# A change to a kernel

A Trainium2 kernel in Tile for eight cores. Each change is traced through the code before it is run; then its result is given, and at the end why.

## The inputs

From the reference program:

~~~python
D_MODEL = 1024
BATCH = 1
SEQ = 1024
DEPTH = 1
HEAD_DIM = 64
RWKV_HEADS = 16
RWKV_DIM = RWKV_HEADS * HEAD_DIM
DECAY_LORA = 64
AAA_LORA = 64
GATE_LORA = 160
GN_EPS = HEAD_DIM * 1e-5
RWKV_IN = 3 * RWKV_DIM + DECAY_LORA + AAA_LORA + GATE_LORA
DIL_GROUPS = ((128, 1), (512, 4), (2048, 16))
HEADS_PER_GROUP = 4
ATTN_HEADS = 3 * HEADS_PER_GROUP
ATTN_DIM = ATTN_HEADS * HEAD_DIM
ATTN_OUT_DIM = HEADS_PER_GROUP * HEAD_DIM
IN_SPLITS = (RWKV_DIM, RWKV_DIM, RWKV_DIM, DECAY_LORA, AAA_LORA, GATE_LORA,
             ATTN_DIM, ATTN_DIM, ATTN_DIM, D_MODEL, D_MODEL)
N_IN = RWKV_IN + 3 * ATTN_DIM + 2 * D_MODEL
MEM_LEN = 256
XATTN_HEADS = 4
XATTN_HEAD_DIM = D_MODEL // XATTN_HEADS
FFN_DIM = 4 * D_MODEL
NORM_EPS = 1e-6
kernel_name = 'hybrid_rwkv7_dilated_alibi_gated'
~~~

## The kernel

This version passes the check below. Parts that the changes do not touch are left out, as marked.

~~~python
import math
import numpy as np
import ml_dtypes
import concourse.bass as bass
from concourse import mybir
ALL = ("core_a", "core_b", "hbm")
BF = mybir.dt.bfloat16
F32 = mybir.dt.float32
F16 = mybir.dt.float16
A = mybir.AluOpType
AF = mybir.ActivationFunctionType
AX = mybir.AxisListType
ds = bass.ds
NEG = -1.0e30
CDEC = math.exp(-0.5)
def input_shard_spec():
    s = {n: (None, ALL) for n in ("w0", "a0", "k_k", "k_a", "gn_w", "gn_b")}
    s["r_k"] = (None, ALL, None)
    for n in ("w2", "a2", "g2"):
        s[n] = (None, None, ALL)
    return s
def _consts():
    I = np.eye(128, dtype=np.float32)
    i = np.arange(128)
    same = (i[:, None] // 64) == (i[None, :] // 64)
    lo = (i[None, :] % 64) < (i[:, None] % 64)
    MX = (same & lo).astype(np.float32)
    MXT = MX.T.copy()
    j64 = np.arange(64)
    Minc = ((i[:, None] % 64) <= j64[None, :]).astype(np.float32)
    ones = same.astype(np.float32)
    J = ones / 64.0
    C = I - J
    return np.concatenate([I, MX, MXT, Minc, ones, J, C], axis=1).astype(ml_dtypes.bfloat16)
def _bias():
    out = np.full((8, 128, 1280), NEG, np.float64)
    slope = 2.0 ** (-8.0 * (np.arange(12) + 1.0) / 12)
    i = np.arange(128)[:, None]
    for p in range(8):
        j, par = p // 2, p % 2
        c = np.arange(384)[None, :]
        st = 2 * i + par + 128 - c
        out[p, :, 0:384] = np.where((st >= 0) & (st <= 128), -slope[j] * st, NEG)
        df = 256 + i - c
        out[p, :, 384:768] = np.where((df >= 0) & (df % 2 == 0) & (df <= 256), -slope[4 + j] * 2 * df, NEG)
        c = np.arange(512)[None, :]
        df = 384 + i - c
        out[p, :, 768:1280] = np.where((df >= 0) & (df % 8 == 0), -slope[8 + j] * 2 * df, NEG)
    return out.astype(np.float32)
def kernel(tc, ins, outs):
    nc = tc.nc
    pe, dve, act, pool_e, sp = nc.tensor, nc.vector, nc.scalar, nc.gpsimd, nc.sync
    G8 = [list(range(8))]
    pid = sp.partition_id()
    hj = pid // 2
    pid_g = pool_e.partition_id()
    par_g = pid_g % 2
    cdram = nc.inline_tensor(_consts(), name="ktab_consts")
    bdram = nc.inline_tensor(_bias(), name="ktab_bias")
    w_in = ins["w_in"]
    const_cm = tc.sbuf_pool(name="const", bufs=1)
    const = const_cm.__enter__()
    wp_cm = tc.sbuf_pool(name="wpost", bufs=1)
    wp = wp_cm.__enter__()
# ... lines 65 to 67 left out
    early = early_cm.__enter__()
    sta_cm = tc.sbuf_pool(name="sta", bufs=1)
    sta = sta_cm.__enter__()
    cnt = [0]
    def T(pool, shape, dt=BF, tag=None, bufs=None):
        cnt[0] += 1
        nm = "t%d" % cnt[0]
        kw = {}
        if tag is not None:
            kw["tag"] = tag
        if bufs is not None:
            kw["bufs"] = bufs
        return pool.tile(shape, dt, name=nm, **kw)
    def ps(shape=(128, 512), dt=F32):
        return T(psum, list(shape), dt, tag="ps")
    def wslice(c0, n):
        return w_in[0, :, c0].rearrange("(k p) c -> p k c", p=128) if not isinstance(c0, int) else \
            w_in[0, :, c0:c0 + n].rearrange("(k p) c -> p k c", p=128)
    cst = T(const, [128, 832])
    act.dma_start(cst[:], cdram[:, :])
    ident = cst[:, 0:128]
    MX, MXT, Minc = cst[:, 128:256], cst[:, 256:384], cst[:, 384:448]
    onesbd, J64, Cmat = cst[:, 448:576], cst[:, 576:704], cst[:, 704:832]
    id16 = T(const, [128, 128], F16)
# ... lines 92 to 99 left out
    xr = ins["x"][0].rearrange("(t p) d -> p t d", p=128)
    xt = []
    for t2 in range(4):
        x_ = T(early, [128, 2, 1024], tag="xt", bufs=4)
        sp.dma_start(x_[:], xr[:, 2 * t2:2 * t2 + 2, :])
        xt.append(x_)
# ... lines 106 to 110 left out
    wrkv = T(sta, [128, 8, 384])
    for q in (1, 0, 2):
        sp.dma_start(wrkv[:, :, 128 * q:128 * q + 128], wslice(ds(pid * 128 + 1024 * q, 128), 128))
    wlora = T(sta, [128, 8, 288])
    sp.dma_start(wlora[:], wslice(3072, 288))
# ... lines 116 to 119 left out
    for w_ in (w2p, a2p, g2b):
# ... lines 121 to 125 left out
    wat = T(sta, [128, 8, 576])
# ... lines 127 to 129 left out
    biasT = T(early, [128, 1280], F32)
    sp.dma_start(biasT[:], bdram[ds(pid, 1), :, :].rearrange("a p c -> (a p) c"))
    x_my = T(const, [128, 1024])
    sp.dma_start(x_my[:], ins["x"][0, ds(pid * 128, 128), :])
    memt = T(sta, [128, 2, 1024], tag="f4", bufs=3)
    sp.dma_start(memt[:], ins["mem"][0].rearrange("(t p) d -> p t d", p=128))
    wkv = T(sta, [128, 8, 256])
    for q in range(2):
        sp.dma_start(wkv[:, :, 128 * q:128 * q + 128],
                     ins["xa_wkv"][0, :, ds(pid * 128 + 1024 * q, 128)].rearrange("(k p) c -> p k c", p=128))
    wg = []
    for q in range(4):
        w_ = T(wp, [128, 8, 512], tag="wr", bufs=4)
# ... lines 143 to 146 left out
    cols = T(const, [128, 45], F32)
    dve.tensor_copy(cols[:], pcol[:])
    colb = T(const, [128, 32])
    dve.tensor_copy(colb[:], pcol[:, 0:32])
    g_mix, g_x, g_mem, g_ffn = (colb[:, 8 * q:8 * q + 8] for q in range(4))
    c_w0, c_a0, c_kk, c_ka, c_gnw, c_gnb, c_rk = (cols[:, 32 + q:33 + q] for q in range(7))
    mu6 = cols[:, 39:45]
    omu = T(const, [128, 6], F32)
# ... lines 155 to 166 left out
    def sumsq(src, ss, eng, junk):
        if eng == "act":
            act.activation(junk[:], src, AF.Square, accum_out=ss)
        else:
            dve.tensor_tensor_reduce(junk[:], src, src, 1.0, 0.0, A.mult, A.add, ss)
    def rstd_of(ss, out, n=1024.0, eps=1e-6):
        act.activation(out, ss, AF.Ln, scale=1.0 / n, bias=epsc[:])
        act.activation(out, out, AF.Exp, scale=-0.5)
# ... lines 175 to 180 left out
    junk = T(const, [128, 1024], tag="junk", bufs=2)
    def to_T(xs, dst, gcol, eng="dve"):
        p_ = ps([128, 8, 128], F16)
        for k in range(8):
            pe.transpose(p_[:, k, :], xs[:, 128 * k:128 * k + 128], id16[:])
        dve.tensor_tensor(dst, p_[:], gcol.unsqueeze(2).to_broadcast([128, 8, 128]), A.mult)
    nT = T(sta, [128, 8, 1024], F16)
    for t2 in range(4):
        ss = T(const, [128, 2], F32, tag="ss", bufs=4)
        for u in range(2):
            jk = T(const, [128, 1024], tag="junk", bufs=2)
            sumsq(xt[t2][:, u, :], ss[:, u:u + 1], "act" , jk)
        rstd_of(ss[:], ss[:])
        for u in range(2):
            xs = T(sta, [128, 1024], F16, tag="xs", bufs=2)
            dve.tensor_scalar(xs[:], xt[t2][:, u, :], ss[:, u:u + 1], None, A.mult)
            t = 2 * t2 + u
            to_T(xs, nT[:, :, 128 * t:128 * t + 128], g_mix)
    def proj(w, c0, n, rhs, ntok=1024):
        out = []
        for hh in range(ntok // 512):
            p_ = ps()
            for k in range(8):
                pe.matmul(p_[0:n, :], lhsT=w[:, k, c0:c0 + n], rhs=rhs[:, k, 512 * hh:512 * hh + 512],
                          start=(k == 0), stop=(k == 7))
            out.append(p_)
        return out
    def shift(pp, q, out, n=128):
        m = mu6[0:n, q:q + 1]
        for hh in range(2):
            r_ = T(sta, [128, 512], F32, tag="shr", bufs=2)
            act.activation(r_[0:n, :], pp[hh][0:n, :], AF.Copy, scale=omu[0:n, q:q + 1])
            o = 512 * hh
            if hh == 0:
                dve.tensor_copy(out[0:n, 0:1], r_[0:n, 0:1])
            else:
                dve.scalar_tensor_tensor(out[0:n, 512:513], pp[0][0:n, 511:512], m, r_[0:n, 0:1], A.mult, A.add)
            dve.scalar_tensor_tensor(out[0:n, o + 1:o + 512], pp[hh][0:n, 0:511], m, r_[0:n, 1:512], A.mult, A.add)
    def E(shape=(128, 1024), dt=BF, tag=None, bufs=None):
        return T(early, list(shape), dt, tag=tag, bufs=bufs)
    def E2(shape=(128, 1024), dt=BF):
        return T(early, list(shape), dt, tag="e2", bufs=12)
    def SA(shape, dt=BF, tag=None, bufs=None):
        return T(sta, list(shape), dt, tag=tag, bufs=bufs)
    At_bd, Bt_bd, Kt_bd, Vt_bd = (E([128, 16, 128], d_, tag="xt", bufs=4) for d_ in (BF, BF, BF, F16))
    for b_ in (At_bd, Bt_bd, Kt_bd, Vt_bd):
        pool_e.memzero(b_[:])
# ... lines 228 to 230 left out
    pk = E2(dt=F16)
    shift(proj(wrkv, 128, 128, nT), 1, pk)
# ... lines 233 to 237 left out
    for hh in range(2):
        h5 = slice(512 * hh, 512 * hh + 512)
        p_ = ps()
# ... lines 241 to 246 left out
    lo1 = E2(dt=F16)
    shift(proj(wlora, 0, 128, nT), 3, lo1)
# ... lines 249 to 251 left out
    for hh in range(2):
        h5 = slice(512 * hh, 512 * hh + 512)
        p_ = ps()
        pe.matmul(p_[:], lhsT=w2p[:], rhs=lo1[:, h5], start=True, stop=True)
        act.activation(s_[:, h5], p_[:], AF.Tanh, scale=0.5, bias=hw0[:])
        p_ = ps()
# ... lines 258 to 262 left out
    P = SA([128, 16, 66])
# ... lines 264 to 266 left out
    Pinv = E2([128, 16, 64])
    act.activation(Pinv[:], cum3, AF.Exp, scale=0.5 * CDEC)
    Pc = E([128, 16], F32)
    act.activation(Pc[:], cum3[:, :, 63:64].rearrange("p c i -> p (c i)"), AF.Exp, scale=-0.5 * CDEC)
    def c3(t_):
        return t_[:].rearrange("p (c i) -> p c i", i=64)
    At = E2([128, 16, 64])
    dve.tensor_tensor(At[:], c3(kkn), P[:, :, 1:65], A.mult)
    nga = E2(dt=F16)
    dve.tensor_scalar(nga[:], ta[:], -0.5, -0.5, A.mult, A.add)
    dve.tensor_tensor(nga[:], nga[:], kkn[:], A.mult)
    kf = E2(dt=F16)
    dve.tensor_scalar(kf[:], ta[:], hka[:], ohka[:], A.mult, A.add)
    dve.tensor_tensor(kf[:], kf[:], pk[:], A.mult)
    for h in range(2):
        hp = slice(64 * h, 64 * h + 64)
        dve.tensor_copy(At_bd[hp, :, 64 * h:64 * h + 64], At[hp])
        dve.tensor_tensor(Bt_bd[hp, :, 64 * h:64 * h + 64], c3(nga)[hp], Pinv[hp], A.mult)
        dve.tensor_tensor(Kt_bd[hp, :, 64 * h:64 * h + 64], c3(kf)[hp], Pinv[hp], A.mult)
    pr = E2(dt=F16)
    shift(proj(wrkv, 0, 128, nT), 0, pr)
    Rt = E([128, 16, 64])
    dve.tensor_tensor(Rt[:], c3(pr), P[:, :, 2:66], A.mult)
    pv = E(dt=F16)
    shift(proj(wrkv, 256, 128, nT), 2, pv)
    for h in range(2):
        hp = slice(64 * h, 64 * h + 64)
        dve.tensor_copy(Vt_bd[hp, :, 64 * h:64 * h + 64], c3(pv)[hp])
# ... lines 295 to 297 left out
    lo2 = E2(dt=F16)
    pool_e.memzero(lo2[:])
    lo1g = E2(dt=F16)
    shift(proj(wlora, 128, 128, nT), 4, lo1g)
    shift(proj(wlora, 256, 32, nT), 5, lo2, 32)
# ... lines 303 to 308 left out
    for hh in range(2):
        h5 = slice(512 * hh, 512 * hh + 512)
        p_ = ps()
# ... lines 312 to 314 left out
        p_ = ps()
# ... lines 316 to 318 left out
    nTp = T(sta, [128, 8, 512], F16)
    nTv = nT[:].rearrange("p k (a two) -> p k a two", two=2)
    for k in range(8):
        pool_e.tensor_copy(nTp[:, k, :].unsqueeze(2), nTv[:, k, :, ds(par_g, 1)])
# ... lines 323 to 328 left out
    (pA,) = proj(wat, 0, 128, nTp, 512)
    act.activation(qz[0][0:64, :], pA[0:64, :], AF.Copy, scale=0.125)
    act.activation(qz[1][64:128, :], pA[64:128, :], AF.Copy, scale=0.125)
    (pD,) = proj(wat, 128, 128, nTp, 512)
    act.activation(k32[:], pD[:], AF.Copy)
    pE = proj(wat, 256, 128, nT)
    for hh in range(2):
# ... lines 336 to 340 left out
    pv1 = ps([128, 8, 64])
    for t in range(8):
        for k in range(8):
            pe.matmul(pv1[:, t, :], lhsT=nT[:, k, 128 * t:128 * t + 128], rhs=wat[:, k, 384:448], start=(k == 0), stop=(k == 7))
# ... lines 345 to 350 left out
    mnT = SA([128, 8, 256], F16, tag="f4", bufs=3)
    ssm = T(const, [128, 2], F32, tag="ss", bufs=4)
    for t in range(2):
        jk = T(const, [128, 1024], tag="junk", bufs=2)
        sumsq(memt[:, t, :], ssm[:, t:t + 1], "act", jk)
    rstd_of(ssm[:], ssm[:])
    for t in range(2):
        xs = T(sta, [128, 1024], F16, tag="xs", bufs=2)
        dve.tensor_scalar(xs[:], memt[:, t, :], ssm[:, t:t + 1], None, A.mult)
        to_T(xs, mnT[:, :, 128 * t:128 * t + 128], g_mem)
    kvm = T(const, [128, 512], F16)
    kva = T(const, [128, 8, 512], F16)
    p_ = ps()
# ... lines 364 to 370 left out
    with tc.collective(replica_groups=G8, shared_outs=[kva[:]], sems=1) as cc:
        (recv,) = cc.sems
        inc = cc.remote_dma_broadcast_einops(kva[:], kvm[:], remote_sem=recv, repeat="R p f -> S p R f")
        cc.wait_inc(recv, inc, acquire=[kva[:]])
    sta_cm.__exit__(None, None, None)
    stb_cm = tc.sbuf_pool(name="stb", bufs=1, reuse_waits="tile")
    stb = stb_cm.__enter__()
    def SB(shape, dt=BF, tag=None, bufs=None):
        return T(stb, list(shape), dt, tag=tag, bufs=bufs)
    def grp(lhs, rhs, c0, n=128):
        p_ = ps([128, 4, n])
        for u in range(4):
            pe.matmul(p_[:, u, :], lhsT=lhs(c0 + u, u), rhs=rhs(c0 + u, u), start=True, stop=True)
        return p_
    def bc(m, n):
        return m.unsqueeze(1).to_broadcast([128, 4, n])
    flip = [0]
    def copy_out(dst, src):
        flip[0] ^= 1
        if flip[0]:
            act.activation(dst, src, AF.Copy)
        else:
            dve.tensor_copy(dst, src)
    f_ = lambda t_: (lambda c, u: t_[:, c, :])
    g_ = lambda t_: (lambda c, u: t_[:, u, :])
    TT, Wb, Gb, M0T, QT, ARB, ARK, Btok, Ktok, Vtok = ([] for _ in range(10))
    for gi in range(4):
        c0 = 4 * gi
        XT = SB([128, 4, 128], tag="XT", bufs=8)
        X = SB([128, 4, 128], tag="X", bufs=8)
        dve.tensor_tensor(XT[:], grp(f_(Bt_bd), f_(At_bd), c0)[:], bc(MXT, 128), A.mult)
        dve.tensor_tensor(X[:], grp(f_(At_bd), f_(Bt_bd), c0)[:], bc(MX, 128), A.mult)
        tt = SB([128, 4, 128], tag="TT", bufs=8)
        dve.tensor_tensor(tt[:], XT[:], bc(ident, 128), A.add)
        TT.append([X, XT, tt])
    side = []
    for lev in range(5):
        for gi in range(4):
            X, XT, tt = TT[gi]
            px = grp(g_(XT), g_(X), 0)
            Xn = SB([128, 4, 128], tag="X", bufs=8)
            act.activation(Xn[:], px[:], AF.Copy)
            if lev < 4:
                pxt = grp(g_(X), g_(XT), 0)
                XTn = SB([128, 4, 128], tag="XT", bufs=8)
                copy_out(XTn[:], pxt[:])
            else:
                XTn = None
            pt = grp(g_(Xn), g_(tt), 0)
            ttn = SB([128, 4, 128], tag="TT", bufs=8)
            dve.tensor_tensor(ttn[:], pt[:], tt[:], A.add)
            TT[gi] = [Xn, XTn, ttn]
    for gi in range(4):
        c0 = 4 * gi
        AakT = SB([128, 4, 128], tag="AakT", bufs=2)
        dve.tensor_tensor(AakT[:], grp(f_(Kt_bd), f_(At_bd), c0)[:], bc(MXT, 128), A.mult)
        arb = SB([128, 4, 64], tag="arb", bufs=4)
        dve.tensor_tensor(arb[:], grp(f_(Bt_bd), f_(Rt), c0, 64)[:], bc(Minc, 64), A.mult)
        ark = SB([128, 4, 64], tag="ark", bufs=4)
        dve.tensor_tensor(ark[:], grp(f_(Kt_bd), f_(Rt), c0, 64)[:], bc(Minc, 64), A.mult)
        toks = []
        for src, tg in ((At_bd, "atok"), (Bt_bd, "btok"), (Kt_bd, "ktok"), (Vt_bd, "vtok")):
            dt_ = F16 if tg == "vtok" else BF
            p_ = ps([128, 4, 128], dt_)
            for u in range(4):
                pe.transpose(p_[:, u, :], src[:, c0 + u, :], id16[:] if dt_ is F16 else ident)
            d_ = SB([128, 4, 128], dt_, tag=tg, bufs=(2 if tg == "atok" else 4))
            copy_out(d_[:], p_[:])
            toks.append(d_)
        atok, btok, ktok, vtok = toks
        akv = SB([128, 4, 128], tag="akv", bufs=2)
        copy_out(akv[:], grp(g_(AakT), g_(vtok), 0)[:])
        tt = TT[gi][2]
        w_ = SB([128, 4, 128], tag="Wb", bufs=2)
        copy_out(w_[:], grp(g_(tt), g_(atok), 0)[:])
        gb = SB([128, 4, 128], tag="Gb", bufs=4)
        copy_out(gb[:], grp(g_(tt), g_(akv), 0)[:])
        m0 = SB([128, 4, 128], tag="M0T", bufs=4)
        dve.tensor_tensor(m0[:], grp(g_(w_), g_(btok), 0)[:], bc(ident, 128), A.add)
        qt = SB([128, 4, 64], tag="QT", bufs=4)
        dve.tensor_tensor(qt[:], grp(g_(w_), g_(arb), 0, 64)[:], Rt[:, c0:c0 + 4, :], A.add)
# ... lines 452 to 456 left out
    Sprev = None
    py = None
    for c in range(16):
        arb, ark, btok, ktok, vtok, gb, m0, qt = side[c // 4]
        u = c % 4
        if c < 15:
            pn = ps([128, 128])
            pe.matmul(pn[:], lhsT=btok[:, u, :], rhs=gb[:, u, :], start=True, stop=False)
            pe.matmul(pn[:], lhsT=ktok[:, u, :], rhs=vtok[:, u, :], start=False, stop=(Sprev is None))
            if Sprev is not None:
                pe.matmul(pn[:], lhsT=m0[:, u, :], rhs=Sprev[:], start=False, stop=True)
            Sn = SB([128, 128], tag="S", bufs=4)
# ... lines 469 to 471 left out
        y_ = py[:, c % 8, :]
        pe.matmul(y_, lhsT=gb[:, u, :], rhs=arb[:, u, :], start=True, stop=False)
        pe.matmul(y_, lhsT=vtok[:, u, :], rhs=ark[:, u, :], start=False, stop=(Sprev is None))
        if Sprev is not None:
            pe.matmul(y_, lhsT=Sprev[:], rhs=qt[:, u, :], start=False, stop=True)
        Sprev = Sn
# ... lines 478 to 481 left out
    for t in range(4):
# ... lines 483 to 488 left out
        S = SB([128, 1280], F32, tag="S1", bufs=1)
# ... lines 490 to 505 left out
        PT = SB([128, 10, 128], tag="PT", bufs=2)
# ... lines 507 to 523 left out
    with tc.collective(replica_groups=G8, shared_outs=[yAR[:]], sems=1) as cc:
        (recv,) = cc.sems
        inc = cc.remote_dma_broadcast_einops(yAR[:], yA[:], remote_sem=recv, rearrange="R p S f -> S p R f")
        cc.wait_inc(recv, inc, acquire=[yAR[:]])
    atT = T(const, [128, 4, 128])
    pool_e.tensor_copy(atT[:].rearrange("p j (i r) -> p j i r", r=2), yAR[:].rearrange("p (j r) i -> p j i r", r=2))
    nmT = E2([128, 8, 128], F16)
    ssx = T(const, [128, 2], F32, tag="ss", bufs=4)
    jk = T(const, [128, 1024], tag="junk", bufs=2)
    sumsq(x_my[:], ssx[:, 0:1], "act", jk)
    rstd_of(ssx[:, 0:1], ssx[:, 0:1])
    xsm = E2(dt=F16)
    dve.tensor_scalar(xsm[:], x_my[:], ssx[:, 0:1], None, A.mult)
    to_T(xsm, nmT[:], g_mix)
    tg = T(const, [128, 4, 512], F16)
    for q in range(4):
        p_ = ps()
        for k in range(8):
            pe.matmul(p_[:], lhsT=nmT[:, k, :], rhs=wg[q][:, k, :], start=(k == 0), stop=(k == 7))
        act.activation(tg[:, q, :], p_[:], AF.Tanh, scale=0.5)
    for hh in range(2):
# ... lines 545 to 560 left out
    with tc.collective(replica_groups=G8, shared_outs=[yR[:]], sems=1) as cc:
        (recv,) = cc.sems
        inc = cc.remote_dma_broadcast_einops(yR[:], yT[:], remote_sem=recv, rearrange="R p S f -> S p R f")
        cc.wait_inc(recv, inc, acquire=[yR[:]])
    def wmat(name, pool=None):
        r = []
        src = ins[name][0].rearrange("(k p) c -> p k c", p=128)
        for hh in range(2):
            w_ = T(pool or wp, [128, 4, 1024], tag="wr", bufs=4)
            sp.dma_start(w_[:], src[:, 4 * hh:4 * hh + 4, :])
            r.append(w_)
        return lambda k: r[k // 4][:, k % 4, :]
# ... lines 573 to 580 left out
    early_cm.__exit__(None, None, None)
    late_cm = tc.sbuf_pool(name="late", bufs=1, reuse_waits="tile")
    late = late_cm.__enter__()
    w_q = wmat("xa_wq", late)
    w_xo = wmat("xa_wo", late)
    w1 = []
    for f in range(8):
        w_ = T(late, [128, 8, 512], tag="w1", bufs=8)
# ... lines 589 to 592 left out
    for f in range(8):
        w_ = T(wp if f < 4 else late, [128, 4, 1024], tag="wr", bufs=4)
# ... lines 595 to 597 left out
    for hh in range(2):
# ... lines 599 to 611 left out
    def plain_T(src, dst):
        p_ = ps([128, 8, 128], F16)
        for k in range(8):
            pe.transpose(p_[:, k, :], src[:, 128 * k:128 * k + 128], id16[:])
        act.activation(dst, p_[:], AF.Copy)
    def tokmat(lT, w, nk):
        out = []
        for hh in range(2):
            p_ = ps()
            for k in range(nk):
                pe.matmul(p_[:], lhsT=lT[:, k, :], rhs=w(k)[:, 512 * hh:512 * hh + 512], start=(k == 0), stop=(k == nk - 1))
            out.append(p_)
        return out
    def norm_T(h, gcol):
        ss = T(late, [128, 2], F32, tag="ss", bufs=4)
        jk = T(late, [128, 1024], tag="junk", bufs=1)
        sumsq(h[:], ss[:, 0:1], "act", jk)
        rstd_of(ss[:, 0:1], ss[:, 0:1])
        xs = T(late, [128, 1024], F16, tag="act1", bufs=2)
        dve.tensor_scalar(xs[:], h[:], ss[:, 0:1], None, A.mult)
        xT = T(late, [128, 8, 128], F16, tag="actT", bufs=2)
        to_T(xs[:], xT[:], gcol)
        return xT
# ... lines 635 to 637 left out
    for hh, p_ in enumerate(tokmat(mT, w_o, 8)):
# ... lines 639 to 643 left out
        p_ = ps([128, 4, 128])
# ... lines 645 to 649 left out
    pm = T(late, [128, 4, 256], F16, tag="pm", bufs=1)
# ... lines 651 to 653 left out
        p_ = ps([128, 2, 256])
# ... lines 655 to 669 left out
        p_ = ps([128, 4, 128])
# ... lines 671 to 677 left out
    for hh, p_ in enumerate(tokmat(oT, w_xo, 8)):
# ... lines 679 to 683 left out
        p_ = ps([128, 4, 128])
# ... lines 685 to 687 left out
        r_ = T(late, [128, 4, 128], tag="relu", bufs=2)
# ... lines 689 to 692 left out
        for hh in range(2):
            pe.matmul(pf[hh][:], lhsT=uT[:, f, :], rhs=w2[f // 4][:, f % 4, 512 * hh:512 * hh + 512], start=(f == 0), stop=(f == 31))
    h3 = T(late, [128, 1024], F32, tag="h", bufs=2)
    for hh in range(2):
# ... lines 697 to 699 left out
    jk = T(late, [128, 1024], tag="junk", bufs=1)
# ... lines 701 to 704 left out
    for hh in range(2):
        h5 = slice(512 * hh, 512 * hh + 512)
        every = T(late, [128, 8, 512], tag="w1", bufs=8)
        with tc.collective(replica_groups=G8, shared_outs=[every[:]], sems=1) as cc:
# ... lines 709 to 717 left out
~~~

## The check

Each version is built for the chip and then run in the instruction-level simulator with its race detector on. The run must end, and the outputs must be finite and agree with the reference within bounds. A version can fail by a data race, a semaphore race, a deadlock, NaN or inf, wrong values, a read of memory that it has not written, or a refusal by the build. The simulator fills memory that was never written with NaN and refuses most reads of bytes that still belong to an earlier tile. Tile gives a tile its slot at its first write; tiles of one tag take their slots in the order in which the code first writes them, while other ready work may be reordered; a deadlock over slots is found when the kernel is built.

## Change 1, to the kernel above

~~~diff
--- before.py
+++ after.py
@@ -23,15 +23,16 @@
     I = np.eye(128, dtype=np.float32)
     i = np.arange(128)
     same = (i[:, None] // 64) == (i[None, :] // 64)
-    lo = (i[None, :] % 64) < (i[:, None] % 64)
-    MX = (same & lo).astype(np.float32)
-    MXT = MX.T.copy()
     j64 = np.arange(64)
-    Minc = ((i[:, None] % 64) <= j64[None, :]).astype(np.float32)
+    r = (i % 64)[:, None]
+    MX = (j64[None, :] < r).astype(np.float32)
+    MXT = (j64[None, :] > r).astype(np.float32)
+    Minc = (j64[None, :] >= r).astype(np.float32)
+    I64 = (j64[None, :] == r).astype(np.float32)
     ones = same.astype(np.float32)
     J = ones / 64.0
     C = I - J
-    return np.concatenate([I, MX, MXT, Minc, ones, J, C], axis=1).astype(ml_dtypes.bfloat16)
+    return np.concatenate([I, MX, MXT, Minc, I64, ones, J, C], axis=1).astype(ml_dtypes.bfloat16)
 def _bias():
     out = np.full((8, 128, 1280), NEG, np.float64)
     slope = 2.0 ** (-8.0 * (np.arange(12) + 1.0) / 12)
@@ -83,11 +84,13 @@
     def wslice(c0, n):
         return w_in[0, :, c0].rearrange("(k p) c -> p k c", p=128) if not isinstance(c0, int) else \
             w_in[0, :, c0:c0 + n].rearrange("(k p) c -> p k c", p=128)
-    cst = T(const, [128, 832])
+    x_my = T(const, [128, 1024])
+    sp.dma_start(x_my[:], ins["x"][0, ds(pid * 128, 128), :])
+    cst = T(const, [128, 768])
     act.dma_start(cst[:], cdram[:, :])
     ident = cst[:, 0:128]
-    MX, MXT, Minc = cst[:, 128:256], cst[:, 256:384], cst[:, 384:448]
-    onesbd, J64, Cmat = cst[:, 448:576], cst[:, 576:704], cst[:, 704:832]
+    MX, MXT, Minc, I64 = (cst[:, 128 + 64 * q:192 + 64 * q] for q in range(4))
+    onesbd, J64, Cmat = (cst[:, 384 + 128 * q:512 + 128 * q] for q in range(3))
     id16 = T(const, [128, 128], F16)
     dve.tensor_copy(id16[:], ident)
     rows = T(const, [45, 128])
@@ -97,12 +100,10 @@
     for q, n in enumerate(("w0", "a0", "k_k", "k_a", "gn_w", "gn_b")):
         pool_e.dma_start(rows[32 + q:33 + q, :], ins[n][:, :])
     pool_e.dma_start(rows[38:39, :], ins["r_k"][0, :, :].rearrange("h d -> (h d)").unsqueeze(0))
-    xr = ins["x"][0].rearrange("(t p) d -> p t d", p=128)
-    xt = []
-    for t2 in range(4):
-        x_ = T(early, [128, 2, 1024], tag="xt", bufs=4)
-        sp.dma_start(x_[:], xr[:, 2 * t2:2 * t2 + 2, :])
-        xt.append(x_)
+    wlora = T(sta, [128, 8, 288])
+    sp.dma_start(wlora[:], wslice(3072, 288))
+    memt = T(sta, [128, 2, 1024], tag="f4", bufs=3)
+    sp.dma_start(memt[:], ins["mem"][0].rearrange("(t p) d -> p t d", p=128))
     mu = ins["shift_mu"]
     for q in range(3):
         sp.dma_start(rows[39 + q:40 + q, :], mu[:, ds(pid * 128 + 1024 * q, 128)])
@@ -111,8 +112,10 @@
     wrkv = T(sta, [128, 8, 384])
     for q in (1, 0, 2):
         sp.dma_start(wrkv[:, :, 128 * q:128 * q + 128], wslice(ds(pid * 128 + 1024 * q, 128), 128))
-    wlora = T(sta, [128, 8, 288])
-    sp.dma_start(wlora[:], wslice(3072, 288))
+    wkv = T(sta, [128, 8, 256])
+    for q in range(2):
+        sp.dma_start(wkv[:, :, 128 * q:128 * q + 128],
+                     ins["xa_wkv"][0, :, ds(pid * 128 + 1024 * q, 128)].rearrange("(k p) c -> p k c", p=128))
     w2p = T(sta, [128, 128])
     a2p = T(sta, [128, 128])
     g2a = T(sta, [128, 128])
@@ -127,19 +130,9 @@
     Q0, K0, V0 = 3360, 3360 + 768, 3360 + 1536
     for slot, (base, g) in enumerate(((Q0, 0), (Q0, 1), (K0, 2), (K0, 1), (K0, 0), (Q0, 2), (V0, 0), (V0, 1), (V0, 2))):
         sp.dma_start(wat[:, :, 64 * slot:64 * slot + 64], wslice(ds(hj * 64 + base + 256 * g, 64), 64))
-    biasT = T(early, [128, 1280], F32)
-    sp.dma_start(biasT[:], bdram[ds(pid, 1), :, :].rearrange("a p c -> (a p) c"))
-    x_my = T(const, [128, 1024])
-    sp.dma_start(x_my[:], ins["x"][0, ds(pid * 128, 128), :])
-    memt = T(sta, [128, 2, 1024], tag="f4", bufs=3)
-    sp.dma_start(memt[:], ins["mem"][0].rearrange("(t p) d -> p t d", p=128))
-    wkv = T(sta, [128, 8, 256])
-    for q in range(2):
-        sp.dma_start(wkv[:, :, 128 * q:128 * q + 128],
-                     ins["xa_wkv"][0, :, ds(pid * 128 + 1024 * q, 128)].rearrange("(k p) c -> p k c", p=128))
     wg = []
     for q in range(4):
-        w_ = T(wp, [128, 8, 512], tag="wr", bufs=4)
+        w_ = T(wp, [128, 8, 512], tag="wr", bufs=5)
         sp.dma_start(w_[:], wslice(5664 + 512 * q, 512))
         wg.append(w_)
     pcol = ps([128, 45], BF)
@@ -148,7 +141,7 @@
     dve.tensor_copy(cols[:], pcol[:])
     colb = T(const, [128, 32])
     dve.tensor_copy(colb[:], pcol[:, 0:32])
-    g_mix, g_x, g_mem, g_ffn = (colb[:, 8 * q:8 * q + 8] for q in range(4))
+    g_mix, g_x, g_mem, g_ffn = ((colb[:, 8 * q:8 * q + 8], cols[:, 8 * q:8 * q + 8]) for q in range(4))
     c_w0, c_a0, c_kk, c_ka, c_gnw, c_gnb, c_rk = (cols[:, 32 + q:33 + q] for q in range(7))
     mu6 = cols[:, 39:45]
     omu = T(const, [128, 6], F32)
@@ -179,32 +172,74 @@
     lnc = T(const, [128, 1], F32)
     dve.memset(lnc[:], 8.0 * math.log(2.0))
     junk = T(const, [128, 1024], tag="junk", bufs=2)
-    def to_T(xs, dst, gcol, eng="dve"):
-        p_ = ps([128, 8, 128], F16)
+    def to_T(xs, dst, gcol):
+        for h4 in range(2):
+            p_ = ps([128, 4, 128], F16)
+            for k in range(4):
+                pe.transpose(p_[:, k, :], xs[:, 512 * h4 + 128 * k:512 * h4 + 128 * k + 128], id16[:])
+            d_ = dst(h4)
+            if h4 == 0:
+                dve.tensor_tensor(d_, p_[:], gcol[0][:, 0:4].unsqueeze(2).to_broadcast([128, 4, 128]), A.mult)
+            else:
+                for k in range(4):
+                    act.activation(d_[:, k, :], p_[:, k, :], AF.Copy, scale=gcol[1][:, 4 + k:5 + k])
+    def sumsq2(src, ss):
+        jk = T(const, [128, 512], tag="junk", bufs=2)
+        act.activation(jk[:], src[:, 0:512], AF.Square, accum_out=ss[:, 0:1])
+        jk2 = T(const, [128, 512], tag="junk", bufs=2)
+        dve.tensor_tensor_reduce(jk2[:], src[:, 512:1024], src[:, 512:1024], 1.0, 0.0, A.mult, A.add, ss[:, 1:2])
+        dve.tensor_tensor(ss[:, 0:1], ss[:, 0:1], ss[:, 1:2], A.add)
+    ssx = T(const, [128, 2], F32, tag="ss", bufs=4)
+    sumsq2(x_my[:], ssx)
+    rstd_of(ssx[:, 0:1], ssx[:, 0:1])
+    xsm = T(sta, [128, 1024], F16, tag="xs", bufs=2)
+    dve.tensor_scalar(xsm[:], x_my[:], ssx[:, 0:1], None, A.mult)
+    nm = [T(const, [128, 4, 128], F16) for _ in range(2)]
+    to_T(xsm, lambda h4: nm[h4][:], g_mix)
+    nTh = [T(sta, [128, 8, 4, 128], F16) for _ in range(2)]
+    def gather(dst, src):
+        with tc.collective(replica_groups=G8, shared_outs=[dst], sems=1) as cc:
+            (recv,) = cc.sems
+            inc = cc.remote_dma_broadcast_einops(dst, src, remote_sem=recv, repeat="R p f -> S p R f")
+            cc.wait_inc(recv, inc, acquire=[dst])
+    def nmk(k):
+        return nm[k // 4][:, k % 4, :]
+    def nTk(k, r0, nr):
+        return nTh[k // 4][:, r0:r0 + nr, k % 4, :]
+    for h4 in range(2):
+        with tc.collective(replica_groups=G8, shared_outs=[nTh[h4][:]], sems=1) as cc:
+            (recv,) = cc.sems
+            inc = cc.remote_dma_broadcast_einops(nTh[h4][:].rearrange("p r k t -> p r (k t)"), nm[h4][:].rearrange("p k t -> p (k t)"),
+                                                 remote_sem=recv, repeat="R p f -> S p R f")
+            cc.wait_inc(recv, inc, acquire=[nTh[h4][:]])
+    lr = T(const, [128, 384], F16)
+    pool_e.memzero(lr[:])
+    p_ = ps()
+    for b, n in ((0, 128), (1, 128), (2, 32)):
         for k in range(8):
-            pe.transpose(p_[:, k, :], xs[:, 128 * k:128 * k + 128], id16[:])
-        dve.tensor_tensor(dst, p_[:], gcol.unsqueeze(2).to_broadcast([128, 8, 128]), A.mult)
-    nT = T(sta, [128, 8, 1024], F16)
-    for t2 in range(4):
-        ss = T(const, [128, 2], F32, tag="ss", bufs=4)
-        for u in range(2):
-            jk = T(const, [128, 1024], tag="junk", bufs=2)
-            sumsq(xt[t2][:, u, :], ss[:, u:u + 1], "act" , jk)
-        rstd_of(ss[:], ss[:])
-        for u in range(2):
-            xs = T(sta, [128, 1024], F16, tag="xs", bufs=2)
-            dve.tensor_scalar(xs[:], xt[t2][:, u, :], ss[:, u:u + 1], None, A.mult)
-            t = 2 * t2 + u
-            to_T(xs, nT[:, :, 128 * t:128 * t + 128], g_mix)
-    def proj(w, c0, n, rhs, ntok=1024):
+            pe.matmul(p_[0:n, 128 * b:128 * b + 128], lhsT=wlora[:, k, 128 * b:128 * b + n], rhs=nmk(k), start=(k == 0), stop=(k == 7))
+    act.activation(lr[:, 0:256], p_[:, 0:256], AF.Copy)
+    act.activation(lr[0:32, 256:384], p_[0:32, 256:384], AF.Copy)
+    lrA = T(sta, [128, 8, 384], F16)
+    gather(lrA[:], lr[:])
+    def proj(w, c0, n, ntok=1024):
         out = []
         for hh in range(ntok // 512):
             p_ = ps()
             for k in range(8):
-                pe.matmul(p_[0:n, :], lhsT=w[:, k, c0:c0 + n], rhs=rhs[:, k, 512 * hh:512 * hh + 512],
-                          start=(k == 0), stop=(k == 7))
+                r_ = nTk(k, 4 * hh, 4) if ntok == 1024 else nTp[:, k, :]
+                pe.matmul(p_[0:n, :], lhsT=w[:, k, c0:c0 + n], rhs=r_, start=(k == 0), stop=(k == 7))
             out.append(p_)
         return out
+    def shift_l(q, out, n=128):
+        src = lrA[0:n, :, 128 * q:128 * q + 128]
+        m = mu6[0:n, 3 + q:4 + q]
+        r_ = T(sta, [128, 8, 128], F16, tag="shl", bufs=1)
+        dve.tensor_scalar(r_[0:n], src, omu[0:n, 3 + q:4 + q], None, A.mult)
+        o3 = out[0:n, :].rearrange("p (r t) -> p r t", t=128)
+        dve.scalar_tensor_tensor(o3[:, :, 1:128], src[:, :, 0:127], m, r_[0:n, :, 1:128], A.mult, A.add)
+        dve.scalar_tensor_tensor(o3[:, 1:8, 0:1], src[:, 0:7, 127:128], m, r_[0:n, 1:8, 0:1], A.mult, A.add)
+        dve.tensor_copy(o3[:, 0:1, 0:1], r_[0:n, 0:1, 0:1])
     def shift(pp, q, out, n=128):
         m = mu6[0:n, q:q + 1]
         for hh in range(2):
@@ -219,17 +254,14 @@
     def E(shape=(128, 1024), dt=BF, tag=None, bufs=None):
         return T(early, list(shape), dt, tag=tag, bufs=bufs)
     def E2(shape=(128, 1024), dt=BF):
-        return T(early, list(shape), dt, tag="e2", bufs=12)
+        return T(early, list(shape), dt, tag="e2", bufs=10)
     def SA(shape, dt=BF, tag=None, bufs=None):
         return T(sta, list(shape), dt, tag=tag, bufs=bufs)
-    At_bd, Bt_bd, Kt_bd, Vt_bd = (E([128, 16, 128], d_, tag="xt", bufs=4) for d_ in (BF, BF, BF, F16))
-    for b_ in (At_bd, Bt_bd, Kt_bd, Vt_bd):
-        pool_e.memzero(b_[:])
     rmask = SA([128, 1024])
     dve.memset(rmask[:], 1.0)
     dve.memset(rmask[:, 0:1024:64], 0.0)
     pk = E2(dt=F16)
-    shift(proj(wrkv, 128, 128, nT), 1, pk)
+    shift(proj(wrkv, 128, 128), 1, pk)
     kkn = E2()
     dve.tensor_scalar(kkn[:], pk[:], nkk[:], None, A.mult)
     sq = E2()
@@ -245,7 +277,7 @@
         act.activation(rinv[:, h5], mx[:], AF.Exp, scale=-0.5, bias=lnc[:])
     dve.tensor_tensor(kkn[:], kkn[:], rinv[:], A.mult)
     lo1 = E2(dt=F16)
-    shift(proj(wlora, 0, 128, nT), 3, lo1)
+    shift_l(0, lo1)
     act.activation(lo1[0:64, :], lo1[0:64, :], AF.Tanh)
     s_ = SA([128, 1024], F32, tag="f4", bufs=3)
     ta = E2(dt=F16)
@@ -270,7 +302,7 @@
     act.activation(Pc[:], cum3[:, :, 63:64].rearrange("p c i -> p (c i)"), AF.Exp, scale=-0.5 * CDEC)
     def c3(t_):
         return t_[:].rearrange("p (c i) -> p c i", i=64)
-    At = E2([128, 16, 64])
+    At = E([128, 16, 64])
     dve.tensor_tensor(At[:], c3(kkn), P[:, :, 1:65], A.mult)
     nga = E2(dt=F16)
     dve.tensor_scalar(nga[:], ta[:], -0.5, -0.5, A.mult, A.add)
@@ -278,28 +310,24 @@
     kf = E2(dt=F16)
     dve.tensor_scalar(kf[:], ta[:], hka[:], ohka[:], A.mult, A.add)
     dve.tensor_tensor(kf[:], kf[:], pk[:], A.mult)
-    for h in range(2):
-        hp = slice(64 * h, 64 * h + 64)
-        dve.tensor_copy(At_bd[hp, :, 64 * h:64 * h + 64], At[hp])
-        dve.tensor_tensor(Bt_bd[hp, :, 64 * h:64 * h + 64], c3(nga)[hp], Pinv[hp], A.mult)
-        dve.tensor_tensor(Kt_bd[hp, :, 64 * h:64 * h + 64], c3(kf)[hp], Pinv[hp], A.mult)
+    Bt = E([128, 16, 64])
+    dve.tensor_tensor(Bt[:], c3(nga), Pinv[:], A.mult)
+    Kt = E([128, 16, 64])
+    dve.tensor_tensor(Kt[:], c3(kf), Pinv[:], A.mult)
     pr = E2(dt=F16)
-    shift(proj(wrkv, 0, 128, nT), 0, pr)
+    shift(proj(wrkv, 0, 128), 0, pr)
     Rt = E([128, 16, 64])
     dve.tensor_tensor(Rt[:], c3(pr), P[:, :, 2:66], A.mult)
     pv = E(dt=F16)
-    shift(proj(wrkv, 256, 128, nT), 2, pv)
-    for h in range(2):
-        hp = slice(64 * h, 64 * h + 64)
-        dve.tensor_copy(Vt_bd[hp, :, 64 * h:64 * h + 64], c3(pv)[hp])
+    shift(proj(wrkv, 256, 128), 2, pv)
     rk_ = E2(dt=F16)
     dve.tensor_scalar(rk_[:], pr[:], c_rk, None, A.mult)
     dve.tensor_tensor(rk_[:], rk_[:], kf[:], A.mult)
     lo2 = E2(dt=F16)
     pool_e.memzero(lo2[:])
     lo1g = E2(dt=F16)
-    shift(proj(wlora, 128, 128, nT), 4, lo1g)
-    shift(proj(wlora, 256, 32, nT), 5, lo2, 32)
+    shift_l(1, lo1g)
+    shift_l(2, lo2, 32)
     gsb = E(dt=F16)
     bon = E(dt=F16)
     act.activation(lo1g[:], lo1g[:], AF.Tanh, scale=0.5)
@@ -317,21 +345,20 @@
         dve.tensor_tensor(bon[:, h5], p_[:], pv[:, h5], A.mult)
     dve.tensor_scalar(bon[:], bon[:], c_gnb, None, A.add)
     nTp = T(sta, [128, 8, 512], F16)
-    nTv = nT[:].rearrange("p k (a two) -> p k a two", two=2)
     for k in range(8):
-        pool_e.tensor_copy(nTp[:, k, :].unsqueeze(2), nTv[:, k, :, ds(par_g, 1)])
+        pool_e.tensor_copy(nTp[:, k, :].rearrange("p (r a) -> p r a", r=8).unsqueeze(3), nTh[k // 4][:, :, k % 4, :].rearrange("p r (a two) -> p r a two", two=2)[:, :, :, ds(par_g, 1)])
     qz = [E([128, 512], F16) for _ in range(3)]
     for q in range(3):
         pool_e.memzero(qz[q][:])
     k32 = E([128, 512], F16)
     k1 = E(dt=F16)
     q3a = SA([64, 1024], F16)
-    (pA,) = proj(wat, 0, 128, nTp, 512)
+    (pA,) = proj(wat, 0, 128, 512)
     act.activation(qz[0][0:64, :], pA[0:64, :], AF.Copy, scale=0.125)
     act.activation(qz[1][64:128, :], pA[64:128, :], AF.Copy, scale=0.125)
-    (pD,) = proj(wat, 128, 128, nTp, 512)
+    (pD,) = proj(wat, 128, 128, 512)
     act.activation(k32[:], pD[:], AF.Copy)
-    pE = proj(wat, 256, 128, nT)
+    pE = proj(wat, 256, 128)
     for hh in range(2):
         act.activation(k1[:, 512 * hh:512 * hh + 512], pE[hh][:], AF.Copy)
         dve.tensor_scalar(q3a[:, 512 * hh:512 * hh + 512], pE[hh][64:128, :], 0.125, None, A.mult)
@@ -341,7 +368,7 @@
     pv1 = ps([128, 8, 64])
     for t in range(8):
         for k in range(8):
-            pe.matmul(pv1[:, t, :], lhsT=nT[:, k, 128 * t:128 * t + 128], rhs=wat[:, k, 384:448], start=(k == 0), stop=(k == 7))
+            pe.matmul(pv1[:, t, :], lhsT=nTk(k, t, 1)[:, 0, :], rhs=wat[:, k, 384:448], start=(k == 0), stop=(k == 7))
     act.activation(v1[:], pv1[:], AF.Copy)
     pv2 = ps([128, 4, 128])
     for t in range(4):
@@ -357,7 +384,7 @@
     for t in range(2):
         xs = T(sta, [128, 1024], F16, tag="xs", bufs=2)
         dve.tensor_scalar(xs[:], memt[:, t, :], ssm[:, t:t + 1], None, A.mult)
-        to_T(xs, mnT[:, :, 128 * t:128 * t + 128], g_mem)
+        to_T(xs, lambda h4: mnT[:, 4 * h4:4 * h4 + 4, 128 * t:128 * t + 128], g_mem)
     kvm = T(const, [128, 512], F16)
     kva = T(const, [128, 8, 512], F16)
     p_ = ps()
@@ -372,18 +399,30 @@
         (recv,) = cc.sems
         inc = cc.remote_dma_broadcast_einops(kva[:], kvm[:], remote_sem=recv, repeat="R p f -> S p R f")
         cc.wait_inc(recv, inc, acquire=[kva[:]])
+    tg = T(const, [128, 4, 512], F16)
+    for q in range(4):
+        p_ = ps()
+        for k in range(8):
+            pe.matmul(p_[:], lhsT=nmk(k), rhs=wg[q][:, k, :], start=(k == 0), stop=(k == 7))
+        act.activation(tg[:, q, :], p_[:], AF.Tanh, scale=0.5)
     sta_cm.__exit__(None, None, None)
     stb_cm = tc.sbuf_pool(name="stb", bufs=1, reuse_waits="tile")
     stb = stb_cm.__enter__()
     def SB(shape, dt=BF, tag=None, bufs=None):
         return T(stb, list(shape), dt, tag=tag, bufs=bufs)
-    def grp(lhs, rhs, c0, n=128):
-        p_ = ps([128, 4, n])
-        for u in range(4):
-            pe.matmul(p_[:, u, :], lhsT=lhs(c0 + u, u), rhs=rhs(c0 + u, u), start=True, stop=True)
+    biasT = T(stb, [128, 1280], F32)
+    sp.dma_start(biasT[:], bdram[ds(pid, 1), :, :].rearrange("a p c -> (a p) c"))
+    HP = (slice(0, 64), slice(64, 128))
+    def grp(lhs, rhs, c0):
+        p_ = ps([128, 8, 64])
+        for u in range(8):
+            for hp in HP:
+                pe.matmul(p_[hp, u, :], lhsT=lhs(c0 + u, u)[hp], rhs=rhs(c0 + u, u)[hp], start=True, stop=True)
         return p_
-    def bc(m, n):
-        return m.unsqueeze(1).to_broadcast([128, 4, n])
+    def bc(m):
+        return m.unsqueeze(1).to_broadcast([128, 8, 64])
+    def cp_a(dst, src):
+        act.activation(dst, src, AF.Copy)
     flip = [0]
     def copy_out(dst, src):
         flip[0] ^= 1
@@ -391,64 +430,64 @@
             act.activation(dst, src, AF.Copy)
         else:
             dve.tensor_copy(dst, src)
+    pv3 = pv[:].rearrange("p (c i) -> p c i", i=64)
     f_ = lambda t_: (lambda c, u: t_[:, c, :])
     g_ = lambda t_: (lambda c, u: t_[:, u, :])
-    TT, Wb, Gb, M0T, QT, ARB, ARK, Btok, Ktok, Vtok = ([] for _ in range(10))
-    for gi in range(4):
-        c0 = 4 * gi
-        XT = SB([128, 4, 128], tag="XT", bufs=8)
-        X = SB([128, 4, 128], tag="X", bufs=8)
-        dve.tensor_tensor(XT[:], grp(f_(Bt_bd), f_(At_bd), c0)[:], bc(MXT, 128), A.mult)
-        dve.tensor_tensor(X[:], grp(f_(At_bd), f_(Bt_bd), c0)[:], bc(MX, 128), A.mult)
-        tt = SB([128, 4, 128], tag="TT", bufs=8)
-        dve.tensor_tensor(tt[:], XT[:], bc(ident, 128), A.add)
+    CH = lambda tag, bufs=2, dt=BF: SB([128, 8, 64], dt, tag=tag, bufs=bufs)
+    TT = []
+    for gi in range(2):
+        c0 = 8 * gi
+        XT = CH("XT", 4)
+        X = CH("X", 4)
+        dve.tensor_tensor(XT[:], grp(f_(Bt), f_(At), c0)[:], bc(MXT), A.mult)
+        dve.tensor_tensor(X[:], grp(f_(At), f_(Bt), c0)[:], bc(MX), A.mult)
+        tt = CH("TT", 4)
+        dve.tensor_tensor(tt[:], XT[:], bc(I64), A.add)
         TT.append([X, XT, tt])
+    for lev in range(5):
+        for gi in range(2):
+            X, XT, tt = TT[gi]
+            Xn = CH("X", 4)
+            cp_a(Xn[:], grp(g_(XT), g_(X), 0)[:])
+            XTn = None
+            if lev < 4:
+                XTn = CH("XT", 4)
+                copy_out(XTn[:], grp(g_(X), g_(XT), 0)[:])
+            ttn = CH("TT", 4)
+            dve.tensor_tensor(ttn[:], grp(g_(Xn), g_(tt), 0)[:], tt[:], A.add)
+            TT[gi] = [Xn, XTn, ttn]
     side = []
-    for lev in range(5):
-        for gi in range(4):
-            X, XT, tt = TT[gi]
-            px = grp(g_(XT), g_(X), 0)
-            Xn = SB([128, 4, 128], tag="X", bufs=8)
-            act.activation(Xn[:], px[:], AF.Copy)
-            if lev < 4:
-                pxt = grp(g_(X), g_(XT), 0)
-                XTn = SB([128, 4, 128], tag="XT", bufs=8)
-                copy_out(XTn[:], pxt[:])
-            else:
-                XTn = None
-            pt = grp(g_(Xn), g_(tt), 0)
-            ttn = SB([128, 4, 128], tag="TT", bufs=8)
-            dve.tensor_tensor(ttn[:], pt[:], tt[:], A.add)
-            TT[gi] = [Xn, XTn, ttn]
-    for gi in range(4):
-        c0 = 4 * gi
-        AakT = SB([128, 4, 128], tag="AakT", bufs=2)
-        dve.tensor_tensor(AakT[:], grp(f_(Kt_bd), f_(At_bd), c0)[:], bc(MXT, 128), A.mult)
-        arb = SB([128, 4, 64], tag="arb", bufs=4)
-        dve.tensor_tensor(arb[:], grp(f_(Bt_bd), f_(Rt), c0, 64)[:], bc(Minc, 64), A.mult)
-        ark = SB([128, 4, 64], tag="ark", bufs=4)
-        dve.tensor_tensor(ark[:], grp(f_(Kt_bd), f_(Rt), c0, 64)[:], bc(Minc, 64), A.mult)
+    for gi in range(2):
+        c0 = 8 * gi
+        AakT = CH("AakT")
+        dve.tensor_tensor(AakT[:], grp(f_(Kt), f_(At), c0)[:], bc(MXT), A.mult)
+        arb = CH("arb")
+        dve.tensor_tensor(arb[:], grp(f_(Bt), f_(Rt), c0)[:], bc(Minc), A.mult)
+        ark = CH("ark")
+        dve.tensor_tensor(ark[:], grp(f_(Kt), f_(Rt), c0)[:], bc(Minc), A.mult)
         toks = []
-        for src, tg in ((At_bd, "atok"), (Bt_bd, "btok"), (Kt_bd, "ktok"), (Vt_bd, "vtok")):
-            dt_ = F16 if tg == "vtok" else BF
-            p_ = ps([128, 4, 128], dt_)
-            for u in range(4):
-                pe.transpose(p_[:, u, :], src[:, c0 + u, :], id16[:] if dt_ is F16 else ident)
-            d_ = SB([128, 4, 128], dt_, tag=tg, bufs=(2 if tg == "atok" else 4))
-            copy_out(d_[:], p_[:])
+        for src, tg_ in ((At, "atok"), (Bt, "btok"), (Kt, "ktok"), (pv3, "vtok")):
+            dt_ = F16 if tg_ == "vtok" else BF
+            idn = id16[:] if tg_ == "vtok" else ident
+            p_ = ps([128, 8, 64], dt_)
+            for u in range(8):
+                for hp in HP:
+                    pe.transpose(p_[hp, u, :], src[hp, c0 + u, :], idn[hp, hp])
+            d_ = CH(tg_, 2, dt_)
+            cp_a(d_[:], p_[:])
             toks.append(d_)
         atok, btok, ktok, vtok = toks
-        akv = SB([128, 4, 128], tag="akv", bufs=2)
-        copy_out(akv[:], grp(g_(AakT), g_(vtok), 0)[:])
+        akv = CH("akv")
+        cp_a(akv[:], grp(g_(AakT), g_(vtok), 0)[:])
         tt = TT[gi][2]
-        w_ = SB([128, 4, 128], tag="Wb", bufs=2)
-        copy_out(w_[:], grp(g_(tt), g_(atok), 0)[:])
-        gb = SB([128, 4, 128], tag="Gb", bufs=4)
-        copy_out(gb[:], grp(g_(tt), g_(akv), 0)[:])
-        m0 = SB([128, 4, 128], tag="M0T", bufs=4)
-        dve.tensor_tensor(m0[:], grp(g_(w_), g_(btok), 0)[:], bc(ident, 128), A.add)
-        qt = SB([128, 4, 64], tag="QT", bufs=4)
-        dve.tensor_tensor(qt[:], grp(g_(w_), g_(arb), 0, 64)[:], Rt[:, c0:c0 + 4, :], A.add)
+        w_ = CH("Wb")
+        cp_a(w_[:], grp(g_(tt), g_(atok), 0)[:])
+        gb = CH("Gb")
+        cp_a(gb[:], grp(g_(tt), g_(akv), 0)[:])
+        m0 = CH("M0T")
+        dve.tensor_tensor(m0[:], grp(g_(w_), g_(btok), 0)[:], bc(I64), A.add)
+        qt = CH("QT")
+        dve.tensor_tensor(qt[:], grp(g_(w_), g_(arb), 0)[:], Rt[:, c0:c0 + 8, :], A.add)
         side.append((arb, ark, btok, ktok, vtok, gb, m0, qt))
     yT = T(const, [128, 8, 128], F16)
     yA = T(const, [128, 8, 64])
@@ -457,23 +496,26 @@
     Sprev = None
     py = None
     for c in range(16):
-        arb, ark, btok, ktok, vtok, gb, m0, qt = side[c // 4]
-        u = c % 4
+        arb, ark, btok, ktok, vtok, gb, m0, qt = side[c // 8]
+        u = c % 8
         if c < 15:
-            pn = ps([128, 128])
-            pe.matmul(pn[:], lhsT=btok[:, u, :], rhs=gb[:, u, :], start=True, stop=False)
-            pe.matmul(pn[:], lhsT=ktok[:, u, :], rhs=vtok[:, u, :], start=False, stop=(Sprev is None))
+            pn = ps([128, 64])
+            for hp in HP:
+                pe.matmul(pn[hp], lhsT=btok[hp, u, :], rhs=gb[hp, u, :], start=True, stop=False)
+                pe.matmul(pn[hp], lhsT=ktok[hp, u, :], rhs=vtok[hp, u, :], start=False, stop=(Sprev is None))
             if Sprev is not None:
-                pe.matmul(pn[:], lhsT=m0[:, u, :], rhs=Sprev[:], start=False, stop=True)
-            Sn = SB([128, 128], tag="S", bufs=4)
+                for hp in HP:
+                    pe.matmul(pn[hp], lhsT=m0[hp, u, :], rhs=Sprev[hp], start=False, stop=True)
+            Sn = SB([128, 64], tag="S", bufs=4)
             dve.tensor_scalar(Sn[:], pn[:], Pc[:, c:c + 1], None, A.mult)
         if c % 8 == 0:
             py = ps([128, 8, 64])
-        y_ = py[:, c % 8, :]
-        pe.matmul(y_, lhsT=gb[:, u, :], rhs=arb[:, u, :], start=True, stop=False)
-        pe.matmul(y_, lhsT=vtok[:, u, :], rhs=ark[:, u, :], start=False, stop=(Sprev is None))
-        if Sprev is not None:
-            pe.matmul(y_, lhsT=Sprev[:], rhs=qt[:, u, :], start=False, stop=True)
+        for hp in HP:
+            y_ = py[hp, u, :]
+            pe.matmul(y_, lhsT=gb[hp, u, :], rhs=arb[hp, u, :], start=True, stop=False)
+            pe.matmul(y_, lhsT=vtok[hp, u, :], rhs=ark[hp, u, :], start=False, stop=(Sprev is None))
+            if Sprev is not None:
+                pe.matmul(y_, lhsT=Sprev[hp], rhs=qt[hp, u, :], start=False, stop=True)
         Sprev = Sn
         if c % 8 == 7:
             hh = c // 8
@@ -527,20 +569,6 @@
         cc.wait_inc(recv, inc, acquire=[yAR[:]])
     atT = T(const, [128, 4, 128])
     pool_e.tensor_copy(atT[:].rearrange("p j (i r) -> p j i r", r=2), yAR[:].rearrange("p (j r) i -> p j i r", r=2))
-    nmT = E2([128, 8, 128], F16)
-    ssx = T(const, [128, 2], F32, tag="ss", bufs=4)
-    jk = T(const, [128, 1024], tag="junk", bufs=2)
-    sumsq(x_my[:], ssx[:, 0:1], "act", jk)
-    rstd_of(ssx[:, 0:1], ssx[:, 0:1])
-    xsm = E2(dt=F16)
-    dve.tensor_scalar(xsm[:], x_my[:], ssx[:, 0:1], None, A.mult)
-    to_T(xsm, nmT[:], g_mix)
-    tg = T(const, [128, 4, 512], F16)
-    for q in range(4):
-        p_ = ps()
-        for k in range(8):
-            pe.matmul(p_[:], lhsT=nmT[:, k, :], rhs=wg[q][:, k, :], start=(k == 0), stop=(k == 7))
-        act.activation(tg[:, q, :], p_[:], AF.Tanh, scale=0.5)
     for hh in range(2):
         h5 = slice(512 * hh, 512 * hh + 512)
         pc = ps()
@@ -566,7 +594,8 @@
         r = []
         src = ins[name][0].rearrange("(k p) c -> p k c", p=128)
         for hh in range(2):
-            w_ = T(pool or wp, [128, 4, 1024], tag="wr", bufs=4)
+            pl = pool[hh] if pool else wp
+            w_ = T(pl, [128, 4, 1024], tag="wr", bufs=5 if pl is wp else 3)
             sp.dma_start(w_[:], src[:, 4 * hh:4 * hh + 4, :])
             r.append(w_)
         return lambda k: r[k // 4][:, k % 4, :]
@@ -581,8 +610,8 @@
     early_cm.__exit__(None, None, None)
     late_cm = tc.sbuf_pool(name="late", bufs=1, reuse_waits="tile")
     late = late_cm.__enter__()
-    w_q = wmat("xa_wq", late)
-    w_xo = wmat("xa_wo", late)
+    w_q = wmat("xa_wq", (wp, late))
+    w_xo = wmat("xa_wo", (late, late))
     w1 = []
     for f in range(8):
         w_ = T(late, [128, 8, 512], tag="w1", bufs=8)
@@ -591,7 +620,7 @@
     w2 = []
     w2src = ins["ffn_w2"][0].rearrange("(q p) c -> p q c", p=128)
     for f in range(8):
-        w_ = T(wp if f < 4 else late, [128, 4, 1024], tag="wr", bufs=4)
+        w_ = T(wp if f < 5 else late, [128, 4, 1024], tag="wr", bufs=5 if f < 5 else 3)
         sp.dma_start(w_[:], w2src[:, 4 * f:4 * f + 4, :])
         w2.append(w_)
     merged = T(late, [128, 1024], F16, tag="act1", bufs=2)
@@ -623,14 +652,14 @@
             out.append(p_)
         return out
     def norm_T(h, gcol):
-        ss = T(late, [128, 2], F32, tag="ss", bufs=4)
-        jk = T(late, [128, 1024], tag="junk", bufs=1)
-        sumsq(h[:], ss[:, 0:1], "act", jk)
+        ss = T(const, [128, 2], F32, tag="ss", bufs=4)
+        sumsq2(h[:], ss)
         rstd_of(ss[:, 0:1], ss[:, 0:1])
         xs = T(late, [128, 1024], F16, tag="act1", bufs=2)
-        dve.tensor_scalar(xs[:], h[:], ss[:, 0:1], None, A.mult)
+        dve.tensor_scalar(xs[:, 0:512], h[:, 0:512], ss[:, 0:1], None, A.mult)
+        act.activation(xs[:, 512:1024], h[:, 512:1024], AF.Copy, scale=ss[:, 0:1])
         xT = T(late, [128, 8, 128], F16, tag="actT", bufs=2)
-        to_T(xs[:], xT[:], gcol)
+        to_T(xs, lambda h4: xT[:, 4 * h4:4 * h4 + 4, :], gcol)
         return xT
     mT = T(late, [128, 8, 128], F16, tag="actT", bufs=2)
     plain_T(merged[:], mT[:])
@@ -647,7 +676,7 @@
                 pe.matmul(p_[:, b, :], lhsT=w_q(k)[:, 512 * b2 + 128 * b:512 * b2 + 128 * b + 128], rhs=xnT[:, k, :],
                           start=(k == 0), stop=(k == 7))
         act.activation(qT[:, 4 * b2:4 * b2 + 4, :], p_[:], AF.Copy, scale=1.0 / 16)
-    pm = T(late, [128, 4, 256], F16, tag="pm", bufs=1)
+    pm = T(late, [128, 4, 256], F16, tag="act1", bufs=2)
     mxx = T(late, [128, 4], F32, tag="mxx", bufs=1)
     smx = T(late, [128, 4], F32, tag="smx", bufs=1)
     for b2 in range(2):
~~~

### Trace

1. Hunks in order.
 - `_consts`: MX and MXT become [128,64], I64 is new; the table is 128+4·64+3·128 = 768 columns.
 - `cst` becomes [128,768] with new slices; `x_my` loads first.
 - The `xt` loads go; `wlora`, `memt` and `wkv` loads move up; `biasT` moves to `stb`; `wr` in `wp` has 5 slots.
 - `g_*` become pairs (bf16, fp32). `to_T` works in two halves. `sumsq2`, `nm`, `nTh`, `gather`, `lr`, `lrA`, `shift_l` are new.
 - `E2` drops to 10 slots; the block-diagonal tiles give way to compact `At`, `Bt`, `Kt`.
 - `nTp`, `proj` and `pv1` read `nTh`; the `tg` block moves up.
 - `grp` uses 64-row halves; chains, state `S` and `py` are rewritten per half.
 - `wmat`, `w2`, `norm_T` and `pm` change pools or tags.

2. Constants. Do the slices match the concatenation? MX is 128:192, MXT 192:256, Minc 256:320, I64 320:384, then 384:512, 512:640 and 640:768. They match. Old MX was column%64 < row%64 inside one head; new MX is `j64 < r`. Minc is the same inequality turned round.

3. Normalised x. Each core norms its own 128 tokens. `sumsq2` writes ss[:,0:1] on ScalarE, ss[:,1:2] on VectorE, then adds; all three are tracked accesses of one fp32 tile, so `rstd_of` sees the sum. The reduce call has the same argument form as the printed `sumsq` branch, and its accumulator is fp32. The bf16 `jk2` only receives elementwise products.
 `to_T`, h4=0: four transposes into a 1024-byte fp16 PSUM tile, multiplied by `gcol[0][:, 0:4]`. h4=1: columns 512 to 1023, with `scale=gcol[1][:, 4+k:5+k]`, an fp32 [128,1]. Feature block 4·h4+k gets its own gain. Every printed caller supplies a function as `dst` and a pair as `gcol`.

4. Gather. Core R sends `nm[h4]` as 512 columns into `nTh[h4][:, R]`. So `nTh[k//4][:, r, k%4, t]` is feature 128k+p of token 128r+t. `proj` with hh=1 takes r=4..7, tokens 512 to 1023: 4·128 = 512 moving columns against a 512-column output, one bank. `pv1` takes r=t, which leaves [128,128] after `[:, 0, :]`. The `nTp` copy has [128,8,64,1] on both sides and selects parity as before. Could a read precede arrival? `cc.wait_inc(recv, inc, acquire=[nTh[h4][:]])` acquires the whole tile, and Tile orders later readers after it.

5. LoRA. The three accumulation groups share one bank and run one after another, so a later first matmul clears bits only of finished groups. The third group writes 32 partitions, and only `p_[0:32, 256:384]` is read. `lr` is zeroed first, so the unwritten 96 partitions are not NaN when sent.
 `shift_l` at block r: tokens 1..127 take `src` 0..126; token 0 of r=1..7 takes token 127 of r−1; token 0 of block 0 takes `r_` alone. Every element of `o3` is written. mu columns 3, 4 and 5 are those the removed calls used. `lo2` rows 32 and up stay zero from `memzero`.

6. Slots. Does `E2` with 10 deadlock? Printed order: pk, kkn, sq, lo1, ta, Pinv, nga, kf, pr, rk_, lo2, lo1g, plus at least `rinv`, whose allocation is left out. When pr is first written, sq and rinv have had their last readers, and neither release depends on a later E2 tile. `X`, `XT` and `TT` have 4 slots for two groups: a level's new tile takes a slot from two levels back, whose readers are already traced. Per-group results live for both groups have two slots each.

7. Space. sta phase: early loses 16384 (xt), 5120 (biasT) and 4096 (E2), and gains 6144 (At, Bt, Kt). sta gains lrA 6144 and shl 2048; nTh replaces nT byte for byte. wp gains 8192, const 2048+768−128. The net is slightly below the old sum. Late phase: wp +8192 and late wr −8192 cancel; const +2688, pm −2048, late `ss` −128 if padded and unused elsewhere; about +512. The absolute total cannot be formed, since other allocations are left out.

8. Compact chains. `grp` at c0=0, u=0: lhsT=Bt[0:64,0,:], rhs=At[0:64,0,:], output p_[0:64,0,:]; then the same on 64:128. The output [128,8,64] fp32 is exactly one bank. Both operands start at one partition, 0 or 64. The old products were block diagonal, so each head's 64×64 block equals the compact half. Transposes use `idn[hp, hp]`, an identity in both halves.

9. Accumulation. In `pn`, hp=0 opens and adds, then hp=1 opens with its own start before `m0` adds to either. Does the second start clear the first's bits? The Trainium skill (PSUM) gives the zero region as bank × written quadrants: quadrants 0–1 and 2–3 are separate. In `py`, u=1's start in quadrants 0–1 comes after u=0's group there has issued all of its adds, so u=0's data stays. At c=8 a new `py` is taken and u=0 matches c%8. For c=0 `Sprev` is None and no add follows; at c=15 the unwritten `Sn` is never read, since c<15 guards the build and the previous state is used.

10. Different row tiles in one bank. Rows 0–63 and rows 64–127 both write one `p_`, back to back. The warning for TensorE is that different row tiles must not write one bank together, and Tile gives two TensorE instructions queue order only. The Trainium skill (PSUM) quotes that prohibition per bank, while its measured error is for two row tiles in one bank × quadrant. Here the halves are also different column tiles, 0:64 and 64:128, with disjoint quadrants, and different column tiles may share a bank. This diagonal pair is not measured as such, so it stays a risk, not a found fault.

11. Late weights. wp's wr takes w_q half 0 and w2 f=0..4; late's three take w_q half 1, both w_xo halves, then f=5..7. The blocked w2 loads wait for q, xo and earlier matmuls, none of which reads w2. `pm` takes an act1 slot after merged and xs, whose readers precede it. `biasT` waits for overlapping sta tiles, and nothing in sta needs a later sp load. `tg` reads `nm` and `wg` before either is released.

12. Weighing. No certain fault appears on the printed lines. The riskiest access is `pe.matmul(p_[hp, u, :]...)` from two row tiles; `HP = (slice(0, 64), slice(64, 128))` keeps the outputs in different quadrants. A PSUM conflict report would be the likeliest failure, then a space refusal. The forecast is a pass.

Verdict before the run: it passes the check (chance of passing: 68 in 100).

### Result

The version passed the check.

## Why change 1 passed

A near version was refused by the build:

~~~text
ValueError: Not enough space for pool "sta" with 82.5625 kb per partition, max_allocated=0 in MemoryType.SB. There was 75.375 kb per partition left
Pool allocated at kernel.py:82
~~~

From that version to this one (the hunks that bear on the fault; 3 others are left out):

~~~diff
--- before.py
+++ after.py
@@ -131,6 +131,4 @@
     for slot, (base, g) in enumerate(((Q0, 0), (Q0, 1), (K0, 2), (K0, 1), (K0, 0), (Q0, 2), (V0, 0), (V0, 1), (V0, 2))):
         sp.dma_start(wat[:, :, 64 * slot:64 * slot + 64], wslice(ds(hj * 64 + base + 256 * g, 64), 64))
-    biasT = T(early, [128, 1280], F32)
-    sp.dma_start(biasT[:], bdram[ds(pid, 1), :, :].rearrange("a p c -> (a p) c"))
     wg = []
     for q in range(4):
@@ -257,5 +255,5 @@
         return T(early, list(shape), dt, tag=tag, bufs=bufs)
     def E2(shape=(128, 1024), dt=BF):
-        return T(early, list(shape), dt, tag="e2", bufs=12)
+        return T(early, list(shape), dt, tag="e2", bufs=10)
     def SA(shape, dt=BF, tag=None, bufs=None):
         return T(sta, list(shape), dt, tag=tag, bufs=bufs)
@@ -413,4 +411,6 @@
     def SB(shape, dt=BF, tag=None, bufs=None):
         return T(stb, list(shape), dt, tag=tag, bufs=bufs)
+    biasT = T(stb, [128, 1280], F32)
+    sp.dma_start(biasT[:], bdram[ds(pid, 1), :, :].rearrange("a p c -> (a p) c"))
     HP = (slice(0, 64), slice(64, 128))
     def grp(lhs, rhs, c0):
~~~

The message concerns SBUF while `early` and `sta` are both open. The near version asked for 82.5625 KiB for `sta` with 75.375 left, so it was 7.1875 KiB, or 7360 bytes, short.

Two differing lines shrink `early`, which is taken before `sta`. `biasT`, 1280 fp32 values, gives back 5120 bytes. `tag="e2", bufs=10` in place of 12 gives back two tiles of 2048 bytes, 4096 in all. The sum is 9216 bytes, so 84.375 KiB remain for 82.5625, a spare of 1856 bytes. Either line alone would still be refused.

`biasT` can move because its new home, `biasT = T(stb, [128, 1280], F32)`, opens after `sta_cm.__exit__`, with its load beside it.

The rule, that pools open together must fit in a partition, comes from the message. The fp32 gain columns and the `pm` tag also differ. The message tests neither, and a version with only those restored was not run.

The diagonal matmuls over `HP` passed the detector. Their outputs lie in different quadrants, but the detector's pass does not settle the chip's row-tile rule.

The trace in hindsight. Step 7 decided it. Recounted: `early` −25600+6144, `sta` +8192, `wp` +8192, `const` +2688, a net of −384 bytes against the kernel that already fit. With the near version's 9216 bytes put back the net is +8832, which agrees with a 7360-byte shortfall if the old spare was 1472.

Step 9 is false in "the unwritten `Sn`": at c=15 no new tile is made, and `Sn` still names the one written at c=14. The c=15 output matmuls read that tile as `Sprev`, and nothing in the printed loop reads it after them.

Step 6 rests on left-out lines for `rinv`, and step 11 for the `wp` loads between `wg` and `w_q`. The build settles both slot doubts and the late space. Step 10's doubt is settled for the checker only.

To carry over. When a change adds gathered copies and an extra weight slot, sum in bytes the pools that are open together, and check that each buffer moved to a later pool is loaded and read only after that pool opens.
